# A change to a kernel

A Trainium2 kernel in Tile for eight cores. Each change is traced through the code before it is run; then its result is given, and at the end why.

## The inputs

From the reference program:

~~~python
D_MODEL = 1024
BATCH = 1
SEQ = 2048
DEPTH = 1
DEC_BATCH = 1
DEC_SEQ = 256
PAST_LEN = 128
MIX_WIDTH = D_MODEL
FNET_WIDTH = D_MODEL // 2
FNET_GROUPS = 4
FNET_GROUP_DIM = FNET_WIDTH // FNET_GROUPS
RET_WIDTH = MIX_WIDTH - FNET_WIDTH
RET_HEADS = 4
RET_HEAD_DIM = RET_WIDTH // RET_HEADS
D_FF = 4 * D_MODEL
CHUNK = 128
ROPE_BASE = 10000.0
EPS = 1e-6
N_MOD = 6
IN_WIDTH = FNET_WIDTH + 4 * RET_WIDTH
SPLITS = (FNET_WIDTH, FNET_WIDTH + RET_WIDTH, FNET_WIDTH + 2 * RET_WIDTH, FNET_WIDTH + 3 * RET_WIDTH)
DECAY_OFFSET_FWD = 0.0
DECAY_OFFSET_BWD = 0.5
kernel_name = "hymba_fnet_retnet_adaln_encoder"
_drawn_inputs = setup_float32
def setup_float32(seed: int = 0) -> dict:
    key = jax.random.key(0)
    ks = jax.random.split(key, 16)
    f32 = jnp.float32
    nrm = lambda k, shape, s: jax.random.normal(k, shape, f32) * s
    return {
        "x_prompt": nrm(ks[0], (BATCH, SEQ, D_MODEL), 1.0),
        "x_sample": nrm(ks[1], (DEC_BATCH, DEC_SEQ, D_MODEL), 1.0),
        "c_prompt": nrm(ks[2], (BATCH, D_MODEL), 1.0),
        "c_sample": nrm(ks[3], (DEC_BATCH, D_MODEL), 1.0),
        "ada_w": nrm(ks[4], (DEPTH, D_MODEL, N_MOD * D_MODEL), 0.5 * D_MODEL ** -0.5),
        "ada_b": nrm(ks[5], (DEPTH, N_MOD * D_MODEL), 0.02),
        "norm_mix": 1.0 + nrm(ks[6], (DEPTH, D_MODEL), 0.02),
        "w_in": nrm(ks[7], (DEPTH, D_MODEL, IN_WIDTH), D_MODEL ** -0.5),
        "w_fnet": nrm(ks[8], (DEPTH, FNET_GROUPS, FNET_GROUP_DIM, FNET_GROUP_DIM), FNET_GROUP_DIM ** -0.5),
        "w_out": nrm(ks[9], (DEPTH, MIX_WIDTH, D_MODEL), MIX_WIDTH ** -0.5),
        "norm_mlp": 1.0 + nrm(ks[10], (DEPTH, D_MODEL), 0.02),
        "w_mlp_in": nrm(ks[11], (DEPTH, D_MODEL, D_FF), D_MODEL ** -0.5),
        "w_mlp_out": nrm(ks[12], (DEPTH, D_FF, D_MODEL), D_FF ** -0.5),
        "norm_final": 1.0 + nrm(ks[13], (D_MODEL,), 0.02),
    }
def setup_float32(seed=0):
    import zlib
    import numpy as np
    out = dict(_drawn_inputs(seed))
    spreads = {}
    factors = {'norm_mix': 8.0, 'norm_mlp': 6.355, 'norm_final': 2.75}
    for name, (base, spread) in spreads.items():
        noise = np.random.default_rng([zlib.crc32(name.encode()), seed]).standard_normal(out[name].shape)
        drawn = base * np.exp(spread * noise) if base else spread * noise
        out[name] = __import__('jax').numpy.asarray(drawn.astype(out[name].dtype))
    for name, factor in factors.items():
        out[name] = (out[name] * factor).astype(out[name].dtype)
    return out
def setup_inputs():
    return {k: jnp.asarray(v).astype(jnp.bfloat16) for k, v in setup_float32(0).items()}
~~~

## The kernel

This version passes the check below.

~~~python
import math
import numpy as np
import ml_dtypes
import concourse.bass as bass
import concourse.tile as tile
from concourse import mybir
from concourse.libnrt import PhysicalAddress, get_dma_mask_from_physical, logical_to_physical_core_id
BF = mybir.dt.bfloat16
F32 = mybir.dt.float32
ACT = mybir.ActivationFunctionType
ALU = mybir.AluOpType
AX = mybir.AxisListType
SP_, SS_ = 2048, 256
D = 1024
EPS = 1e-6
GROUPS = [list(range(8))]
_AX8 = ("core_a", "core_b", "hbm")
def input_shard_spec():
    return {
        "x_sample": (None, _AX8, None),
    }
def _bf(a):
    return np.ascontiguousarray(np.asarray(a, np.float32)).astype(ml_dtypes.bfloat16)
def _tables():
    T = {}
    h = np.arange(4, dtype=np.float64)
    lgf = np.log1p(-np.exp2(-5.0 - h))
    lgb = np.log1p(-np.exp2(-5.5 - h))
    sc = 128.0 ** -0.5
    p = np.arange(128)
    a = 2 * np.pi * np.outer(p, p) / 128.0
    n = 1 / math.sqrt(128.0)
    T["cs"] = _bf(np.stack([np.cos(a) * n, -np.sin(a) * n], 1))
    diff = p[None, :] - p[:, None]
    m = np.where(diff[:, None] >= 0, np.exp(lgf[None, :, None] * np.maximum(diff, 0)[:, None]),
                 np.exp(lgb[None, :, None] * np.maximum(-diff, 0)[:, None])) * sc
    T["mask"] = _bf(m)
    chunk = np.stack([np.arange(8), 15 - np.arange(8)], 1).astype(np.float64)
    lam = 128 * (lgb - lgf)
    zf = np.broadcast_to(np.exp(lgf[None, :] * (127 - p)[:, None])[None, :, None], (8, 128, 2, 4))
    zb = np.exp(lgb * p[None, :, None, None] - lam * (16 - chunk)[:, None, :, None])
    T["zeta"] = _bf(np.stack([zf, zb], 3) * sc)
    xf = np.broadcast_to(np.exp(lgf[:, None] * (p + 1)[None])[None], (8, 4, 128)).reshape(8, 512)
    xb = np.exp(lgb[None, :, None, None] * (128 - p) + lam[None, :, None, None] * (15 - chunk)[:, None, :, None])
    xi = np.concatenate([xf, xb.reshape(8, 1024)], 1)[:, None]
    T["xi"] = _bf(np.broadcast_to(xi, (8, 128, 1536)))
    inv = 10000.0 ** (-np.arange(64) / 64.0)
    def rot(pos):
        ang = pos[..., None] * inv
        c, s = np.cos(ang), np.sin(ang)
        return np.stack([np.concatenate([c, c], -1), np.concatenate([-s, s], -1)], -2)
    pos = chunk[:, None, :] * 128 + p[None, :, None]
    T["rot"] = _bf(rot(pos))
    poss = np.arange(8)[:, None] * 32 + np.arange(32)[None]
    T["rots"] = _bf(rot(poss))
    s = np.arange(8)[None, :] * 128 + p[:, None]
    d = np.zeros((8, 128, 8, 4, 2, 33), np.float32)
    for r in range(8):
        for rho in range(4):
            k = 128 * r + 4 * np.arange(33) + rho
            an = 2 * np.pi * ((s[:, :, None] * k[None, None]) % 2048) / 2048.0
            d[r, :, :, rho, 0] = np.cos(an)
            d[r, :, :, rho, 1] = np.sin(an)
    d = d / math.sqrt(2048.0)
    T["dft"] = _bf(np.concatenate([d[:, :, 0:4, 0].reshape(8, 128, 264), d[:, :, 0:4, 2].reshape(8, 128, 264),
                                   d[:, :, :, 1::2].reshape(8, 128, 1056)], 2))
    s2 = 32 * (p[:, None] // 16) + 16 * np.arange(2)[None, :] + p[:, None] % 16
    ds_ = np.zeros((8, 128, 2, 2, 32), np.float32)
    ms = np.zeros((8, 128, 2, 4, 32), np.float32)
    for r in range(8):
        k = 32 * r + np.arange(32)
        an = 2 * np.pi * ((s2[:, :, None] * k) % 256) / 256.0
        ds_[r, :, :, 0] = np.cos(an)
        ds_[r, :, :, 1] = np.sin(an)
        df = k[None, None, :] - s2[:, :, None]
        ms[r] = np.where(df[:, :, None] >= 0, np.exp(lgf[None, None, :, None] * np.maximum(df, 0)[:, :, None]),
                         np.exp(lgb[None, None, :, None] * np.maximum(-df, 0)[:, :, None])) * sc
    T["dfts"] = _bf((ds_ / 16.0).reshape(8, 128, 2, 64))
    T["masks"] = _bf(ms.reshape(8, 128, 256))
    g = np.exp(lgf * 128)[np.arange(8) // 2]
    T["gam"] = np.ascontiguousarray(np.broadcast_to(g[:, None, None], (8, 128, 1))).astype(np.float32)
    return T
def kernel(tc, ins, outs):
    nc = tc.nc
    T = {k: nc.inline_tensor(v, name="tab_" + k) for k, v in _tables().items()}
    V, S, G, PE = nc.vector, nc.scalar, nc.gpsimd, nc.tensor
    MULT, ADD, SUB = ALU.mult, ALU.add, ALU.subtract
    DEP = mybir.DependencyInfo(mybir.DependencyClass.Sync, mybir.DependencyReason.DATA)
    SCHED = mybir.DependencyInfo(mybir.DependencyClass.NoSync, mybir.DependencyReason.SCHED_ONLY)
    triggers = []
    def exchange(pairs, stream, after=None, **pat):
        outs_ = [o for o, _ in pairs]
        with tc.collective(replica_groups=GROUPS, shared_outs=outs_, sems=1, stream=stream) as cc:
            (recv,) = cc.sems
            inc = 0
            for o, i in pairs:
                inc += cc.remote_dma_broadcast_einops(o, i, remote_sem=recv, **pat)
                if after is not None:
                    tc.add_manual_dep(cc.last_trigger.ins, after.ins.name, DEP)
                if triggers:
                    tc.add_manual_dep(cc.last_trigger.ins, triggers[-1].ins.name, SCHED)
                triggers.append(cc.last_trigger)
            cc.wait_inc(recv, inc, acquire=outs_)
    def route(arm, rank):
        mine = arm.logical % 8
        node = arm.node_id_4
        me = logical_to_physical_core_id(arm.logical, node)
        peer = logical_to_physical_core_id(arm.logical - mine + rank, node)
        pa = PhysicalAddress.from_phys(peer, node_id=node)
        return pa.pnc, pa.rid, get_dma_mask_from_physical(me, peer)
    def to_rank0(pairs, bufs):
        count = len(pairs(1))
        with tc.collective(replica_groups=GROUPS, shared_outs=bufs, sems=count, stream="out") as cc:
            for arm in tc.SwitchCoreId([mybir.EngineType.Pool], n=128):
                mine = arm.logical % 8
                if mine == 0:
                    cc.wait_entry_barrier(synchronizes=bufs)
                    inc = 0
                    for r in range(1, 8):
                        me = logical_to_physical_core_id(arm.logical, arm.node_id_4)
                        peer = logical_to_physical_core_id(arm.logical + r, arm.node_id_4)
                        inc += get_dma_mask_from_physical(peer, me).bit_count()
                    for recv, (o, _, whole) in zip(cc.sems, pairs(1)):
                        cc.wait_inc(recv, inc, acquire=[whole])
                else:
                    pnc, rid, mask = route(arm, 0)
                    for recv, (o, i, _) in zip(cc.sems, pairs(mine)):
                        cc.remote_dma(o, i, remote_sem=recv, pid=pnc, routing_id=rid, dma_engine_mask=mask)
    bulk = []
    def load(out, in_, after=None, lag=2):
        d = nc.sync.dma_start(out=out, in_=in_)
        if after is not None:
            tc.add_manual_dep(d.ins, after.ins.name, DEP)
        if len(bulk) >= lag:
            tc.add_manual_dep(d.ins, bulk[-lag].ins.name, DEP)
        bulk.append(d)
        return d
    ORD = {mybir.EngineType.PE, mybir.EngineType.DVE, mybir.EngineType.Activation, mybir.EngineType.SP}
    with (tc.sbuf_pool(name="A", bufs=1) as A, tc.psum_pool(name="ps", bufs=1) as PSP,
          tc.manual_schedule(engines=ORD)):
        def mm(shape=(128, 512), dt=F32):
            return PSP.tile(list(shape), dt, name="mm", tag="mm", bufs=5)
        def trp(shape):
            return PSP.tile(list(shape), BF, name="tr", tag="tr", bufs=2)
        def small(shape):
            return PSP.tile(list(shape), F32, name="sm", tag="sm", bufs=1)
        def sb(name, shape, dt=BF, tag=None, bufs=1):
            return A.tile(list(shape), dt, name=name, tag=tag or name, bufs=bufs)
        def ring(name, shape=(128, 8, 512)):
            return A.tile(list(shape), BF, name=name, tag="w", bufs=11)
        def sl(name):
            return T[name][bass.ds(pid, 1)].squeeze(0)
        adaw = ins["ada_w"][0].rearrange("(k p) n -> p k n", p=128)
        winv = ins["w_in"][0].rearrange("(k p) n -> p k n", p=128)
        adaA = sb("adaA", (128, 8, 256))
        craw = sb("craw", (16, 128))
        xp = sb("xp", (128, 2, 1024), tag="xp")
        xsm = sb("xsm", (32, 1024), tag="xsm")
        identb = sb("identb", (128, 128))
        S.preload_act_table_set("silu_and_others")
        win = [None] * 5
        win[0] = ring("win0")
        S.dma_start(out=win[0][:, 0:8:4, :], in_=winv[:, 0:8:4, 0:512])
        S.dma_start(out=craw[0:8, :], in_=ins["c_prompt"][0].rearrange("(k p) -> k p", p=128))
        S.dma_start(out=craw[8:16, :], in_=ins["c_sample"][0].rearrange("(k p) -> k p", p=128))
        graw = sb("graw", (56, 128))
        graw2 = sb("graw2", (16, 128))
        pid = nc.sync.partition_id()
        G.memset(identb[:], 0.0)
        G.affine_select(out=identb[:], in_=identb[:], compare_op=ALU.not_equal, fill=1.0, base=0,
                        pattern=[[-1, 128]], channel_multiplier=1)
        nc.sync.dma_start(out=adaA[:], in_=adaw[:, :, bass.ds(pid * 256, 256)])
        nc.sync.dma_start(out=xp[:, 0, :], in_=ins["x_prompt"][0][bass.ds(pid * 128, 128), :])
        nc.sync.dma_start(out=xp[:, 1, :], in_=ins["x_prompt"][0][bass.ds(pid * -128 + 1920, 128), :])
        nc.sync.dma_start(out=graw[8:56, :], in_=ins["ada_b"][0].rearrange("(k p) -> k p", p=128))
        nc.sync.dma_start(out=graw[0:8, :], in_=ins["norm_mix"][0].rearrange("(k p) -> k p", p=128))
        cs = sb("c_cs", (128, 2, 128))
        nc.sync.dma_start(out=cs[:], in_=T["cs"][:])
        wf = sb("c_wf", (128, 4, 128))
        nc.sync.dma_start(out=wf[:], in_=ins["w_fnet"][0].rearrange("g c d -> c g d"))
        load(win[0][:, 1:8:4, :], winv[:, 1:8:4, 0:512])
        nc.sync.dma_start(out=xsm[:], in_=ins["x_sample"][0])
        eps = sb("eps", (128, 1), F32)
        V.memset(eps[:], EPS)
        onesb = sb("onesb", (128, 512))
        V.memset(onesb[:], 1.0)
        cT = sb("cT", (128, 8, 32))
        V.memset(cT[:], 0.0)
        ssq = sb("ssq", (128, 5), F32)
        V.memset(ssq[:], 1.0)
        def warm(n, tag="mm", bufs=5):
            pw = PSP.tile([128, 512], F32, name="pw", tag=tag, bufs=bufs)
            for _ in range(n):
                PE.matmul(pw[:], lhsT=onesb[:, 0:128], rhs=onesb[:], start=True, stop=True)
        warm(8)
        csil = sb("csil", (16, 128))
        junk = sb("junk", (128, 1024), tag="rsq", bufs=2)
        S.activation(csil[:], craw[:], ACT.Silu)
        S.preload_act_table_set("natural_log_exp_and_others")
        pc = trp([128, 16])
        PE.transpose(pc[:], csil[:], identb[0:16, 0:16])
        V.tensor_copy(cT[:, :, 0:2], pc[:].rearrange("p (c k) -> p k c", c=2))
        def mods_mm(wt, Q, nm):
            pm = small([128, 128])
            for k in range(8):
                for q in range(Q):
                    PE.matmul(pm[q * 32:(q + 1) * 32, :], lhsT=cT[:, k, :], rhs=wt[:, k, q * 128:(q + 1) * 128],
                              start=(k == 0), stop=(k == 7), skip_group_check=True)
            mo = sb("mo" + nm, (128, 128))
            last = (S.copy if nm == "B" else V.tensor_copy)(mo[0:32 * Q], pm[0:32 * Q])
            mg = sb("mg" + nm, (8 * Q, 2, 128), tag="st" if nm == "A" else "adaA")
            exchange([(mg[:, c], mo[c:32 * Q:32, :]) for c in range(2)], "m" + nm, repeat="R q f -> S (R q) f")
            return mg, last
        def mods_t(mg, Q, bT, nm):
            pt = trp([128, 2, 8 * Q])
            for c in range(2):
                PE.transpose(pt[:, c, :], mg[:, c, :], identb[0:8 * Q, 0:8 * Q])
            mt = sb("mt" + nm, (128, 8 * Q, 2), F32)
            for c in range(2):
                V.tensor_tensor(mt[:, :, c], pt[:, c, :], bT, ADD)
            return mt
        xT = sb("xT", (128, 8, 288))
        hT = sb("hT", (128, 8, 288))
        dg = sb("dg", (128, 2, 128), tag="rt1", bufs=2)
        xns = sb("xns", (32, 1024), tag="xns")
        rawT = []
        def raw_t(t):
            pt = PSP.tile([128, 8, 128], BF, name="rawt", tag="sm", bufs=1) if t else mm((128, 8, 128), BF)
            for k in range(8):
                PE.transpose(pt[:, k, :], xp[:, t, k * 128:(k + 1) * 128], identb[:])
            rawT.append(pt)
        junk2 = sb("junk2", (128, 1024), tag="rsq", bufs=2)
        bia = sb("bia", (128, 2), F32)
        lnv = sb("lnv", (128, 3), F32)
        rstd = sb("rstd", (128, 3), F32)
        def rst(t, P=128):
            S.activation(lnv[0:P, t:t + 1], ssq[0:P, t:t + 1], ACT.Ln, bias=eps[0:P, :], scale=1.0 / D)
            S.activation(rstd[0:P, t:t + 1], lnv[0:P, t:t + 1], ACT.Exp, scale=-0.5)
        mgA, moA = mods_mm(adaA, 2, "A")
        gT = sb("gT", (128, 72), F32)
        for a in (2, 3):
            load(win[0][:, a:8:4, :], winv[:, a:8:4, 0:512], after=moA, lag=9)
        raw_t(0)
        xt_ = [mm((128, 2, 2, 128)) for _ in range(4)]
        warm(2, "tr", 2)
        pg = trp((128, 56))
        PE.transpose(pg[:], graw[:], identb[0:56, 0:56])
        for t in range(2):
            V.scalar_tensor_tensor(junk2[:, 0:512], xp[:, t, 0:512], 1.0, xp[:, t, 0:512], MULT, MULT,
                                   accum_out=ssq[:, t:t + 1])
            S.activation(junk[:, 512:1024], xp[:, t, 512:1024], ACT.Square, accum_out=ssq[:, 3 + t:4 + t])
            S.activation(bia[:, t:t + 1], ssq[:, 3 + t:4 + t], ACT.Identity, bias=eps[:], scale=1.0 / D)
        for t in range(2):
            S.activation(lnv[:, t:t + 1], ssq[:, t:t + 1], ACT.Ln, bias=bia[:, t:t + 1], scale=1.0 / D)
        S.activation(rstd[:, 0:2], lnv[:, 0:2], ACT.Exp, scale=-0.5)
        V.tensor_copy(gT[:, 0:56], pg[:])
        raw_t(1)
        S.copy(xT[:, :, 0:128], rawT[0][:])
        mtA = mods_t(mgA, 2, gT[:, 8:24], "A")
        for t in range(2):
            V.tensor_scalar(dg[:, t, :], identb[:], rstd[:, t:t + 1], None, MULT)
        cdw = sb("cdw", (128, 3, 4, 128))
        pcd = []
        for i in range(2):
            pcd.append(PSP.tile([128, 512], F32, name="pcd", tag="tr", bufs=2))
            PE.matmul(pcd[i][:], lhsT=cs[:, i, :], rhs=wf[:].rearrange("c g d -> c (g d)"), start=True, stop=True)
        G1 = sb("G1", (128, 8, 2), F32)
        V.scalar_tensor_tensor(G1[:], mtA[:, 8:16, :], 1.0, gT[:, 0:8].unsqueeze(2).to_broadcast([128, 8, 2]), ADD, MULT)
        for b in (0, 2, 1, 3):
            for t in range(2):
                for k in range(2):
                    f0 = (2 * b + k) * 128
                    PE.matmul(xt_[b][:, k, t, :], lhsT=xp[:, t, f0:f0 + 128], rhs=dg[:, t, :], start=True, stop=True)
        def mod1(eng, dst, src, k, c):
            if eng is S:
                S.activation(dst, src, ACT.Identity, bias=mtA[:, k, c:c + 1], scale=G1[:, k, c:c + 1])
            else:
                V.tensor_scalar(dst, src, G1[:, k, c:c + 1], mtA[:, k, c:c + 1], MULT, ADD)
        for k in (0, 4, 1, 5, 2, 6, 3, 7):
            mod1(S if k >= 4 else V, hT[:, k, 0:256], xt_[k // 2][:, k % 2].rearrange("p t i -> p (t i)"), k, 0)
        S.activation(junk[0:32, :], xsm[:], ACT.Square, accum_out=ssq[0:32, 2:3])
        rst(2, 32)
        V.tensor_copy(cdw[:, 0].rearrange("p g d -> p (g d)"), pcd[0][:])
        for i in (1, 2):
            V.tensor_scalar(cdw[:, i].rearrange("p g d -> p (g d)"), pcd[1][:], 1.0 if i == 1 else -1.0, None, MULT)
        V.tensor_scalar(xns[:], xsm[:], rstd[0:32, 2:3], None, MULT)
        win1a = []
        def loadw(i, lag=2):
            win[i] = ring(f"win{i}")
            for a in range(2):
                d = load(win[i][:, a * 4:a * 4 + 4, :], winv[:, a * 4:a * 4 + 4, i * 512:(i + 1) * 512],
                         lag=lag if a == 0 else 2)
                if i == 1:
                    win1a.append(d)
        def cst(name, shape, dt=BF, src=None):
            t = sb("c_" + name, shape, dt)
            nc.sync.dma_start(out=t[:], in_=src if src is not None else T[name][:])
            return t
        loadw(2, 4)
        rot = cst("rot", (128, 2, 2, 128), src=sl("rot"))
        rots = cst("rots", (32, 2, 128), src=sl("rots"))
        zeta = cst("zeta", (128, 2, 2, 4), src=sl("zeta"))
        nc.sync.dma_start(out=graw2[0:8, :], in_=ins["norm_mlp"][0].rearrange("(k p) -> k p", p=128))
        nc.sync.dma_start(out=graw2[8:16, :], in_=ins["norm_final"][:].rearrange("(k p) -> k p", p=128))
        zetaf = sb("zetaf", (128, 8), F32)
        V.tensor_copy(zetaf[:].rearrange("p (t h) -> p t h", t=2), zeta[:, :, 1, :])
        loadw(3)
        gam = cst("gam", (128, 1), F32, src=sl("gam"))
        loadw(1)
        loadw(4)
        dft_ = ring("dft", (128, 4096))
        load(dft_[:, 0:1584], sl("dft"))
        dfte = dft_[:, 0:528].rearrange("p (a c f) -> p a c f", a=2, c=4)
        dfto = dft_[:, 528:1584].rearrange("p (c a f) -> p c a f", c=8, a=2)
        mxt = ring("mxt", (128, 4096))
        load(mxt[:, 0:512], T["mask"][:].rearrange("p h i -> p (h i)"))
        load(mxt[:, 512:2048], sl("xi"), lag=3)
        mask = mxt[:, 0:512].rearrange("p (h i) -> p h i", h=4)
        xi = [mxt[:, 512:1024].rearrange("p (h i) -> p h i", h=4).unsqueeze(2).to_broadcast([128, 4, 2, 128]),
              mxt[:, 1024:2048].rearrange("p (h t i) -> p h t i", h=4, t=2)]
        dfts = cst("dfts", (128, 2, 64), src=sl("dfts"))
        masks = cst("masks", (128, 256), src=sl("masks"))
        adaB = ring("adaB", (128, 8, 512))
        adaB_loads = [(adaB[:, a:b, :], adaw[:, a:b, bass.ds(pid * 512 + 2048, 512)]) for a, b in ((0, 4), (4, 6), (6, 8))]
        load(*adaB_loads[1])
        load(*adaB_loads[0])
        woutv = ins["w_out"][0].rearrange("(k p) n -> p k n", p=128)
        wout, wout_loads = [], []
        for i in range(2):
            wout.append(ring(f"wout{i}"))
            for a in range(2):
                wout_loads.append((wout[i][:, a * 4:a * 4 + 4, :], woutv[:, a * 4:a * 4 + 4, i * 512:(i + 1) * 512]))
        u = sb("u", (128, 2, 2, 256))
        kr = sb("kr", (128, 2, 512))
        qr = sb("qr", (128, 2, 512), tag="xns")
        v = sb("v", (128, 2, 512), tag="xsm")
        sp = sb("sp", (32, 4, 512))
        def proj(i, t):
            ps = mm()
            for j, k in enumerate((0, 4, 1, 5, 2, 6, 3, 7)):
                PE.matmul(ps[:], lhsT=hT[:, k, t * 128:(t + 1) * 128], rhs=win[i][:, k, :],
                          start=(j == 0), stop=(j == 7))
            return ps
        def rotary(dst, src, cosb, sina, sinb, P, nm, E=V, ops=None):
            t1 = sb("rt1" + nm, (P, 4, 128), tag="rt1", bufs=2)
            t2 = sb("rt2" + nm, (P, 4, 2, 64), tag="rt2", bufs=2)
            s4 = src.rearrange("p (h z d) -> p h z d", h=4, z=2)
            todo = [
                (t1[:], src.rearrange("p (h d) -> p h d", h=4), cosb.unsqueeze(1).to_broadcast([P, 4, 128]), MULT),
                (t2[:, :, 0, :], s4[:, :, 1, :], sina.unsqueeze(1).to_broadcast([P, 4, 64]), MULT),
                (t2[:, :, 1, :], s4[:, :, 0, :], sinb.unsqueeze(1).to_broadcast([P, 4, 64]), MULT),
                (dst, t1[:].rearrange("p h d -> p (h d)"), t2[:].rearrange("p h z d -> p (h z d)"), ADD)]
            for args in todo:
                if ops is None:
                    E.tensor_tensor(*args)
                else:
                    ops.append(lambda args=args: E.tensor_tensor(*args))
        ug = sb("ug", (128, 2, 8, 2, 256), tag="big")
        S.copy(u[:, :, 0, :], proj(0, 0)[:].rearrange("p (z f) -> p z f", z=2))
        S.copy(u[:, :, 1, :], proj(0, 1)[:].rearrange("p (z f) -> p z f", z=2))
        pt2 = trp([128, 8, 32])
        for k in range(8):
            PE.transpose(pt2[:, k, :], xns[:, k * 128:(k + 1) * 128], identb[0:32, 0:32])
        exchange([(ug[:, 0], u[:, 0])], "u0", repeat="R p t f -> S p R t f")
        exchange([(ug[:, 1], u[:, 1])], "u1", after=win1a[0], repeat="R p t f -> S p R t f")
        ue = sb("ue", (128, 2, 8, 256))
        ulo = [ug[:, z, :, 0, :] for z in range(2)]
        uhi = [ug[:, z, 7::-1, 1, :] for z in range(2)]
        def ue_op(z):
            V.tensor_tensor(ue[:, z], ulo[z], uhi[z], ADD)
        uee = [ug[:, z, 0:4, 1, :] for z in range(2)]
        ueo = [ue[:, z, 0:4, :] for z in range(2)]
        def uo_op(z):
            V.tensor_tensor(ulo[z], ulo[z], uhi[z], SUB)
            for c in (0, 2):
                G.tensor_tensor(uee[z][:, c:c + 2], ue[:, z, c:c + 2], ue[:, z, 4 + c:6 + c], ADD)
            for c in (0, 2):
                G.tensor_tensor(ueo[z][:, c:c + 2], ue[:, z, c:c + 2], ue[:, z, 4 + c:6 + c], SUB)
        for k in range(8):
            mod1(V, hT[:, k, 256:288], pt2[:, k, :], k, 1)
        for t in range(2):
            raw = sb(f"rawk{t}", (128, 512), tag="raw", bufs=2)
            S.copy(raw[:], proj(2, t)[:])
            rotary(kr[:, t, :], raw[:], rot[:, t, 0, :], rot[:, t, 1, 0:64], rot[:, t, 1, 64:128], 128, f"k{t}")
            if t == 1:
                S.copy(xT[:, :, 128:256], rawT[1][:])
        pt = trp([128, 8, 32])
        for k in range(8):
            PE.transpose(pt[:, k, :], xsm[:, k * 128:(k + 1) * 128], identb[0:32, 0:32])
        S.copy(xT[:, :, 256:288], pt[:])
        pg = trp([128, 16])
        PE.transpose(pg[:], graw2[:], identb[0:16, 0:16])
        V.tensor_copy(gT[:, 56:72], pg[:])
        vz = sb("vz", (128, 2, 2, 512), tag="xp")
        for t in range(2):
            S.copy(v[:, t, :], proj(3, t)[:])
            if t:
                uo_op(0)
            else:
                ue_op(0)
            V.tensor_tensor(vz[:, t, 0, :].rearrange("p (h e) -> p h e", h=4),
                            v[:, t, :].rearrange("p (h e) -> p h e", h=4),
                            zeta[:, t, 0, :].unsqueeze(2).to_broadcast([128, 4, 128]), MULT)
            for h in range(4):
                S.activation(vz[:, t, 1, h * 128:(h + 1) * 128], v[:, t, h * 128:(h + 1) * 128], ACT.Copy,
                             scale=zetaf[:, t * 4 + h:t * 4 + h + 1])
        rawq = [sb(f"rawq{t}", (128, 512), tag="raw", bufs=2) for t in range(2)]
        def rotary_ops(t):
            ops = []
            rotary(qr[:, t, :], rawq[t][:], rot[:, t, 0, :], rot[:, t, 1, 0:64], rot[:, t, 1, 64:128], 128, f"q{t}",
                   ops=ops)
            return ops
        def rotary_q(t):
            for op in rotary_ops(t):
                op()
        def qk_t(src):
            pt = trp([128, 4, 2, 128])
            for t in range(2):
                for h in range(4):
                    PE.transpose(pt[:, h, t, :], src[:, t, h * 128:(h + 1) * 128], identb[:])
            return pt
        kT = sb("kT", (128, 4, 2, 128), tag="rsq", bufs=2)
        qT = sb("qT", (128, 4, 256))
        pkt = qk_t(kr)
        S.copy(kT[:], pkt[:])
        st = sb("st", (128, 8, 2, 2, 64))
        def states(t):
            for dr in range(2):
                pk = mm()
                for h in range(4):
                    PE.matmul(pk[:, h * 128:(h + 1) * 128], lhsT=kr[:, t, h * 128:(h + 1) * 128],
                              rhs=vz[:, t, dr, h * 128:(h + 1) * 128], start=True, stop=True)
                S.copy(st[:, :, t ^ dr, dr, :], pk[:].rearrange("p (s e) -> p s e", e=64))
        states(0)
        S.copy(rawq[0][:], proj(1, 0)[:])
        ue_op(1)
        rotary_q(0)
        uo_op(1)
        states(1)
        srx = sb("srx", (128, 8, 2, 2, 64), tag="adaA")
        exchange([(srx[:].rearrange("p r q a e -> p r (q a e)"), st[:].rearrange("p r q a e -> p r (q a e)"))], "s1",
                 rearrange="R p S f -> S p R f")
        pss = mm()
        order = [0, 2, 3, 1]
        for k in range(8):
            for gi, i in enumerate(order):
                PE.matmul(pss[gi * 32:(gi + 1) * 32, :], lhsT=hT[:, k, 256:288], rhs=win[i][:, k, :],
                          start=(k == 0), stop=(k == 7), skip_group_check=True)
        raws = sb("raws", (32, 2, 512))
        S.copy(raws[:, 0, :], pss[32:64, :])
        S.copy(sp[:, 0, :], pss[0:32, :])
        S.copy(sp[:, 2, :], pss[64:96, :])
        S.copy(raws[:, 1, :], pss[96:128, :])
        rotary(sp[:, 1, :], raws[:, 0, :], rots[:, 0, :], rots[:, 1, 0:64], rots[:, 1, 64:128], 32, "ks")
        sg_ = sb("sg_", (128, 2, 1536), tag="sg_")
        exchange([(sg_[:], sp[:, 0:3, :].rearrange("p a f -> p (a f)"))], "sg", repeat="R (a p) f -> S (R p) a f", sizes={"a": 2})
        sgv = sg_[:].rearrange("p a (x f) -> p a x f", x=3)
        S.copy(rawq[1][:], proj(1, 1)[:])
        pso = sb("pso", (128, 8, 2, 2, 64))
        V.memset(pso[:, 0, 0], 0.0)
        where = [(c, 0) if c < 8 else (15 - c, 1) for c in range(16)]
        side = rotary_ops(1)
        for (r, q), (r1, q1) in zip(where, where[1:]):
            scan_op = V.scalar_tensor_tensor(pso[:, r1, q1], pso[:, r, q], gam[:, 0:1], srx[:, r, q], MULT, ADD)
            if side:
                side.pop(0)()
        pst = sb("pst", (128, 8, 2, 2, 64), tag="s4a")
        exchange([(pst[:].rearrange("p r q a e -> p r (q a e)"), pso[:].rearrange("p r q a e -> p r (q a e)"))], "s2",
                 rearrange="R p S f -> S p R f")
        rotary(sp[:, 3, :], raws[:, 1, :], rots[:, 0, :], rots[:, 1, 0:64], rots[:, 1, 64:128], 32, "qs", G)
        kTs = sb("kTs", (128, 4, 2, 128), tag="raws")
        qTs = sb("qTs", (128, 4, 32))
        def sample_t():
            pt = trp([128, 4, 2, 128])
            for jc in range(2):
                for h in range(4):
                    PE.transpose(pt[:, h, jc, :], sgv[:, jc, 1, h * 128:(h + 1) * 128], identb[:])
            S.copy(kTs[:], pt[:])
            pt = trp([128, 4, 32])
            for h in range(4):
                PE.transpose(pt[:, h, :], sp[:, 3, h * 128:(h + 1) * 128], identb[0:32, 0:32])
            S.copy(qTs[:], pt[:])
        S.preload_act_table_set("silu_and_others")
        pid_a = nc.partition_id(engines=[mybir.EngineType.SP, mybir.EngineType.Activation])
        sgl = sb("sgl", (128, 4, 288))
        for m in range(4):
            ps = mm()
            for k in range(8):
                PE.matmul(ps[:, 0:288], lhsT=win[4][:, k, m * 128:(m + 1) * 128], rhs=hT[:, k, :],
                          start=(k == 0), stop=(k == 7))
            S.activation(sgl[:, m, :], ps[:, 0:288], ACT.Silu)
            if m == 2:
                pqt = qk_t(qr)
                S.copy(qT[:].rearrange("p h (t i) -> p h t i", t=2), pqt[:])
        S.preload_act_table_set("natural_log_exp_and_others")
        for i, (o, src) in enumerate(adaB_loads[2:] + wout_loads):
            load(o, src, after=scan_op if i == 0 else None, lag=3)
        wmiv = ins["w_mlp_in"][0].rearrange("(k p) n -> p k n", p=128)
        wmov = ins["w_mlp_out"][0].rearrange("(k p) n -> p k n", p=128)
        wmi, wmo = [], []
        for i in range(8):
            wmi.append(ring(f"wmi{i}"))
            load(wmi[i][:], wmiv[:, :, i * 512:(i + 1) * 512])
        for i in range(8):
            wmo.append(ring(f"wmo{i}", (128, 4, 1024)))
            load(wmo[i][:], wmov[:, i * 4:(i + 1) * 4, :])
        mixT = sb("mixT", (128, 8, 288))
        qx = sb("qx", (128, 2, 4, 256), tag="xp")
        for dr in range(2):
            (G if dr else V).tensor_tensor(qx[:, dr].rearrange("p h (t i) -> p h t i", t=2),
                                          qT[:].rearrange("p h (t i) -> p h t i", t=2), xi[dr], MULT)
        def rnorm_a(ps, P, nm):
            sq = sb("rsq" + nm, (P, 512), F32, tag="rsq", bufs=2)
            S.activation(sq[:], ps[0:P, :], ACT.Square)
            s1 = sb("rs1" + nm, (P, 4), F32, tag="rs1", bufs=3)
            V.tensor_reduce(s1[:], sq[:].rearrange("p (h e) -> p h e", h=4), AX.X, ADD)
            return ps, P, nm, s1
        def rnorm_b(st_):
            ps, P, nm, s1 = st_
            s2 = sb("rs2" + nm, (P, 4), F32, tag="rs2", bufs=3)
            S.activation(s2[:], s1[:], ACT.Ln, bias=eps[0:P, :], scale=1.0 / 128)
            s3 = sb("rs3" + nm, (P, 4), F32, tag="rs3", bufs=3)
            S.activation(s3[:], s2[:], ACT.Exp, scale=-0.5)
            rn = sb("rn" + nm, (P, 4, 128), tag="rn", bufs=3)
            V.tensor_tensor(rn[:], ps[0:P, :].rearrange("p (h e) -> p h e", h=4),
                            s3[:].unsqueeze(2).to_broadcast([P, 4, 128]), MULT)
            return rn
        PQ = sb("PQ", (128, 2304))
        PQ0, PQ1 = (PQ[:, t * 1024:t * 1024 + 1024].rearrange("p (g z k) -> p g z k", g=4, z=2) for t in range(2))
        PQs = PQ[:, 2048:2304].rearrange("p (g z k) -> p g z k", g=4, z=2)
        def fnet_half(ps, g, par):
            z, f0 = g // 2, g % 2 * 128
            blocks = ps[:, 0:264].rearrange("p (a f) -> p a f", a=4)
            if par:
                for c in range(8):
                    PE.matmul(blocks[:, 1::2, :], lhsT=ulo[z][:, c, f0:f0 + 128], rhs=dfto[:, c],
                              start=(c == 0), stop=(c == 7))
            else:
                for a, src in enumerate((uee, ueo)):
                    for c in range(4):
                        PE.matmul(blocks[:, 2 * a, :], lhsT=src[z][:, c, f0:f0 + 128], rhs=dfte[:, a, c],
                                  start=(c == 0), stop=(c == 3))
        def fnet_evac(ps, g):
            f = ps[:, 0:264].rearrange("p (a z m) -> p z m a", a=4, z=2)
            S.copy(PQ0[:, g].rearrange("p z (m a) -> p z m a", a=4), f[:, :, 0:32, :])
            base = ps[:, 0:264]
            dst = PQ1[:, g].rearrange("p z (n a) -> p z n a", a=4)
            src = bass.AP(base.tensor, base.offset + 229, [list(base.ap[0]), [33, 2], [-1, 32], [-66, 3]])
            V.tensor_copy(dst[:, :, :, 1:4], src)
            src = bass.AP(base.tensor, base.offset + 32, [list(base.ap[0]), [33, 2], [-1, 32]])
            V.tensor_copy(dst[:, :, :, 0], src)
        def fnet_dft(g):
            ps = mm()
            fnet_half(ps, g, 0)
            fnet_half(ps, g, 1)
            fnet_evac(ps, g)
        def fnet_sample():
            ps = mm((128, 4, 2, 32))
            for g in range(4):
                for jc in range(2):
                    PE.matmul(ps[:, g].rearrange("p z k -> p (z k)"), lhsT=sgv[:, jc, 0, g * 128:(g + 1) * 128],
                              rhs=dfts[:, jc, :], start=(jc == 0), stop=(jc == 1))
            S.copy(PQs, ps[:])
        def fnet_w(g):
            ps = mm()
            for lo, hi, src, w in ((0, 128, PQ0, 1), (128, 256, PQ1, 2), (256, 288, PQs, 1)):
                for z in range(2):
                    PE.matmul(ps[:, lo:hi], lhsT=cdw[:, w if z else 0, g, :], rhs=src[:, g, z, :],
                              start=(z == 0), stop=(z == 1))
            S.copy(mixT[:, g, :], ps[:, 0:288])
        sT = sb("sT", (128, 2, 4, 128), tag="u")
        for t in range(2):
            ps = mm((128, 4, 128))
            for h in range(4):
                PE.matmul(ps[:, h, :], lhsT=kT[:, h, t, :], rhs=qT[:, h, t * 128:(t + 1) * 128], start=True, stop=True)
            V.tensor_tensor(sT[:, t], ps[:], mask, MULT)
        def uo_half(g):
            fnet_half(psf[g], g, 1)
            fnet_evac(psf[g], g)
        psf = []
        for g in range(3):
            psf.append(mm())
            fnet_half(psf[g], g, 0)
        sample_t()
        for g in range(3):
            uo_half(g)
        pss = PSP.tile([128, 2, 4, 32], F32, name="pss", tag="tr", bufs=2)
        for jc in range(2):
            for h in range(4):
                PE.matmul(pss[:, jc, h, :], lhsT=kTs[:, h, jc, :], rhs=qTs[:, h, :], start=True, stop=True)
        sTs = sb("sTs", (128, 2, 4, 32))
        V.tensor_tensor(sTs[:], pss[:], masks[:].rearrange("p (a h i) -> p a h i", a=2, h=4), MULT)
        rns = []
        for t in range(2):
            ps = mm()
            for h in range(4):
                PE.matmul(ps[:, h * 128:(h + 1) * 128], lhsT=sT[:, t, h, :],
                          rhs=v[:, t, h * 128:(h + 1) * 128], start=(h == 0), stop=False, skip_group_check=True)
            for h in range(4):
                for dr in range(2):
                    PE.matmul(ps[:, h * 128:(h + 1) * 128], lhsT=qx[:, dr, h, t * 128:(t + 1) * 128],
                              rhs=pst[:, 2 * h:2 * h + 2, t ^ dr, dr, :], start=False, stop=(dr == 1),
                              skip_group_check=True)
            rns.append(rnorm_a(ps, 128, f"p{t}"))
        rn0 = rnorm_b(rns[0])
        mgB, _ = mods_mm(adaB, 4, "B")
        def rn_t(rn, P, lo):
            pt = trp([128, 4, P])
            for h in range(4):
                PE.transpose(pt[:, h, :], rn[:, h, :], identb[0:P, 0:P])
            V.tensor_tensor(mixT[:, 4:8, lo:lo + P], pt[:], sgl[:, :, lo:lo + P], MULT)
        ps = mm()
        for h in range(4):
            for jc in range(2):
                PE.matmul(ps[0:32, h * 128:(h + 1) * 128], lhsT=sTs[:, jc, h, :],
                          rhs=sgv[:, jc, 2, h * 128:(h + 1) * 128], start=(jc == 0), stop=(jc == 1))
        fnet_sample()
        rn1 = rnorm_b(rns[1])
        fnet_dft(3)
        fnet_w(0)
        rn_t(rn0, 128, 0)
        rss = rnorm_a(ps, 32, "s")
        fnet_w(1)
        rn_t(rn1, 128, 128)
        for g in range(2, 4):
            fnet_w(g)
        mtB = mods_t(mgB, 4, gT[:, 24:56], "B")
        gt1, sh2, gt2 = mtB[:, 0:8], mtB[:, 8:16], mtB[:, 24:32]
        G2 = sb("G2", (128, 8, 2), F32)
        V.scalar_tensor_tensor(G2[:], mtB[:, 16:24, :], 1.0, gT[:, 56:64].unsqueeze(2).to_broadcast([128, 8, 2]), ADD, MULT)
        rn2 = rnorm_b(rss)
        gdiag = sb("gdiag", (128, 8, 128), tag="u")
        def parts(lo, hi):
            if lo < 256:
                yield lo, min(hi, 256), 0
            if hi > 256:
                yield max(lo, 256), hi, 1
        def resid(dst, ps, base, gate, m, lo, hi):
            for a, b, c in parts(lo, hi):
                V.scalar_tensor_tensor(dst[:, m, a:b], ps[:, a - lo:b - lo], gate[:, m, c:c + 1], base[:, m, a:b],
                                       MULT, ADD)
        x1T = sb("x1T", (128, 8, 288), tag="hT")
        x2T = sb("x2T", (128, 8, 288), tag="PQ")
        h2T = sb("h2T", (128, 8, 288), tag="ue")
        aT = sb("aT", (128, 32, 288), tag="big")
        ys = []
        korder = [0, 1, 4, 5, 6, 7, 2, 3]
        fill = []
        def flush(n=99):
            for _ in range(min(n, len(fill))):
                fill.pop(0)()
        def w_out(lo, hi, first=None):
            n = hi - lo
            box, sqs = [], []
            pre = {}
            def some(m, js):
                if m not in pre:
                    pre[m] = mm()
                for j in js:
                    k = korder[j]
                    PE.matmul(pre[m][:, 0:n], lhsT=wout[m // 4][:, k, (m % 4) * 128:(m % 4 + 1) * 128],
                              rhs=mixT[:, k, lo:hi], start=(j == 0), stop=(j == 7))
            for m in range(8):
                some(m, range(8))
                if first and m == 4:
                    first()
                ps = pre[m]
                flush(({1: 2, 2: 1, 3: 2, 4: 2, 5: 2, 6: 2, 7: 2} if lo else {6: 1}).get(m, 0))
                resid(x1T, ps, xT, gt1, m, lo, hi)
                sq = sb(f"sq{lo}{m}", (128, n), tag="sq", bufs=6)
                sqs.append(sq)
                if lo:
                    G.tensor_tensor(sq[:], x1T[:, m, lo:hi], x1T[:, m, lo:hi], MULT)
                else:
                    S.activation(sq[:], x1T[:, m, lo:hi], ACT.Square)
                    for i in range(m - 2, m - 1 if m < 7 else 8):
                        if i > 0 and i % 4:
                            acc = sqs[i // 4 * 4]
                            V.tensor_tensor(acc[:], acc[:], sqs[i][:], ADD)
                def stat(sq=sq if lo else sqs[m // 4 * 4], m=m):
                    if not box:
                        box.append(small([128, n]))
                    PE.matmul(box[0][:], lhsT=onesb[:, 0:128], rhs=sq[:], start=(m == (0 if lo else 3)), stop=(m == 7))
                if lo or m % 4 == 3:
                    fill.append(stat)
            def norm():
                ln = sb(f"ln{lo}", (128, n), F32, tag="ln", bufs=2)
                S.activation(ln[:], box[0][:], ACT.Ln, bias=eps[:], scale=1.0 / D)
                rs = sb(f"rs{lo}", (128, n), tag="rs", bufs=2)
                S.activation(rs[:], ln[:], ACT.Exp, scale=-0.5)
                tmp = sb(f"tmp{lo}", (128, 8, n), tag="s4a")
                box.append(tmp)
                V.tensor_tensor(tmp[:], x1T[:, :, lo:hi], rs[:].unsqueeze(1).to_broadcast([128, 8, n]), MULT)
            def mod(k):
                for a, b, c in parts(lo, hi):
                    if lo == 0 and k % 4 != 2:
                        S.activation(h2T[:, k, a:b], box[1][:, k, a - lo:b - lo], ACT.Identity,
                                     bias=sh2[:, k, c:c + 1], scale=G2[:, k, c:c + 1])
                    else:
                        (G if c else V).tensor_scalar(h2T[:, k, a:b], box[1][:, k, a - lo:b - lo], G2[:, k, c:c + 1],
                                        sh2[:, k, c:c + 1], MULT, ADD)
            fill.append(norm)
            for k in range(8):
                fill.append(lambda k=k: mod(k))
        def mlp_in(lo, hi, m0, m1):
            n = hi - lo
            for m in range(m0, m1):
                ps = mm()
                for k in range(8):
                    PE.matmul(ps[:, 0:n], lhsT=wmi[m // 4][:, k, (m % 4) * 128:(m % 4 + 1) * 128],
                              rhs=h2T[:, k, lo:hi], start=(k == 0), stop=(k == 7))
                rl = sb(f"rl{lo}{m}", (128, n), tag="rl", bufs=3)
                S.activation(rl[:], ps[:, 0:n], ACT.Relu)
                V.tensor_tensor(aT[:, m, lo:hi], rl[:], rl[:], MULT)
                flush(2)
        def mlp_out(lo, hi, nm):
            n = hi - lo
            sqo = sb(f"sqo{nm}", (128, 8, n), tag=("xns", "xsm", "qT")["abc".index(nm)])
            box = []
            def acc(ps, m, k0, k1):
                for k in range(k0, k1):
                    PE.matmul(ps[:, 0:n], lhsT=wmo[k // 4][:, k % 4, m * 128:(m + 1) * 128], rhs=aT[:, k, lo:hi],
                              start=(k == 0), stop=(k == 31))
                    if m == 7 and k == 20:
                        flush(7)
                    if (m, k) == ((1, 8) if nm == "c" else (0, 24)):
                        flush()
            early = {}
            if nm == "a":
                for m in range(3):
                    early[m] = mm()
                    acc(early[m], m, 0, 28)
            for m in range(8):
                ps = early[m] if m in early else mm()
                acc(ps, m, 28 if m in early else 0, 32)
                resid(x2T, ps, x1T, gt2, m, lo, hi)
                V.tensor_tensor(sqo[:, m, :], x2T[:, m, lo:hi], x2T[:, m, lo:hi], MULT)
                def stat(m=m):
                    if m == 0:
                        box.append(small([n, 1]))
                    PE.matmul(box[0][:], lhsT=sqo[:, m, :], rhs=onesb[:, 0:1], start=(m == 0), stop=(m == 7))
                fill.append(stat)
            def part(i, w):
                py = mm((n, w)) if nm == "c" else PSP.tile([n, w], F32, name="py", tag="tr", bufs=2)
                for k in range(w // 128):
                    c = i * (w // 128) + k
                    PE.matmul(py[:, k * 128:(k + 1) * 128], lhsT=x2T[:, c, lo:hi], rhs=gdiag[:, c, :],
                              start=True, stop=True)
                return py
            def fin():
                ln = sb(f"fl{nm}", (n, 1), F32)
                S.activation(ln[:], box[0][:], ACT.Ln, bias=eps[0:n, :], scale=1.0 / D)
                rs = sb(f"fr{nm}", (n, 1), F32)
                S.activation(rs[:], ln[:], ACT.Exp, scale=-0.5)
                y = sb(f"y{nm}", (n, 2, 512), tag={"a": "st", "b": "pso", "c": "kr"}[nm])
                w = 256 if nm == "c" else 512
                yf = y[:].rearrange("p h f -> p (h f)")
                py = [part(i, w) for i in range(1024 // w)]
                for i in range(0, 1024 // w, 2):
                    S.activation(yf[:, i * w:i * w + w], py[i][:], ACT.Copy, scale=rs[:])
                    V.tensor_scalar(yf[:, i * w + w:i * w + 2 * w], py[i + 1][:], rs[:], None, MULT)
                ys.append((y, lo, hi))
            fill.append(fin)
        def late_t():
            rn_t(rn2, 32, 256)
        w_out(0, 128, late_t)
        w_out(128, 288)
        mlp_in(0, 128, 0, 12)
        for k in range(8):
            fill.append(lambda k=k: V.tensor_scalar(gdiag[:, k, :], identb[:], gT[:, 64 + k:65 + k], None, MULT))
        mlp_in(128, 288, 0, 12)
        mlp_in(0, 288, 12, 32)
        flush()
        mlp_out(0, 128, "a")
        mlp_out(128, 240, "b")
        mlp_out(240, 288, "c")
        flush()
        ga = [ring(f"ga{h}") for h in range(2)]
        gb = [ring("gb0"), sb("gb1", (128, 8, 512), tag="ue")]
        gc = sb("gc", (128, 3, 1024), tag="sg_")
        ya, yb, yc = (y for y, _, _ in ys)
        def pairs(r):
            out = []
            for h in range(2):
                out.append((ga[h][:, r, :], ya[:, h, :], ga[h][:, 1:8, :]))
            for h in range(2):
                out.append((gb[h][0:112, 7 - r, :], yb[:, h, :], gb[h][0:112, 0:7, :]))
            for h in range(2):
                hs = slice(h * 512, h * 512 + 512)
                p0 = 16 * (7 - r)
                q = 32 * (r % 4)
                both = [(gc[p0:p0 + 16, 0, hs], yc[0:16, h, :], gc[:, 0, hs]),
                        (gc[q:q + 32, 1 + r // 4, hs], yc[16:48, h, :], gc[:, 1:3, hs])]
                out += both
            return out
        to_rank0(pairs, [ga[0][:], ga[1][:], gb[0][:], gb[1][:], gc[:]])
        oa = outs[0][0][0:1024, :].rearrange("(r q) d -> q r d", q=128)
        ob = outs[0][0][1024:2048, :].rearrange("(r q) d -> q r d", q=128)
        oc = outs[0][0][1024:2048, :].rearrange("(r q) d -> r q d", q=128)
        o1 = outs[1][0]
        def last_store(h):
            hs = slice(h * 512, h * 512 + 512)
            prompt = [(oc[0:7, 112:128, hs], gc[0:112, 0, hs])]
            sample = [(o1[32:128, hs], gc[32:128, 1, hs]), (o1[128:256, hs], gc[:, 2, hs])]
            return [e.dma_start(out=o, in_=i) for e, (o, i) in zip((nc.sync, nc.sync, S), prompt + sample)]
        with tc.If(pid_a == 0):
            nc.sync.dma_start(out=oa[:, 0, :], in_=ya[:].rearrange("p h f -> p (h f)"))
            for h in range(2):
                nc.sync.dma_start(out=oa[:, 1:8, h * 512:h * 512 + 512], in_=ga[h][:, 1:8, :])
            nc.sync.dma_start(out=ob[0:112, 7, :], in_=yb[:].rearrange("p h f -> p (h f)"))
            for h in range(2):
                gbd = nc.sync.dma_start(out=ob[0:112, 0:7, h * 512:h * 512 + 512], in_=gb[h][0:112, 0:7, :])
            own = [S.dma_start(out=outs[0][0][2032:2048, :], in_=yc[0:16].rearrange("p h f -> p (h f)")),
                   S.dma_start(out=o1[0:32, :], in_=yc[16:48].rearrange("p h f -> p (h f)"))]
            own += last_store(0) + last_store(1)
            for d in own:
                tc.add_manual_dep(d.ins, gbd.ins.name, SCHED)
~~~

## The check

Each version is built for the chip and then run in the instruction-level simulator with its race detector on. The run must end, and the outputs must be finite and agree with the reference within bounds. A version can fail by a data race, a semaphore race, a deadlock, NaN or inf, wrong values, a read of memory that it has not written, or a refusal by the build. The simulator fills memory that was never written with NaN and refuses most reads of bytes that still belong to an earlier tile. Tile gives a tile its slot at its first write; tiles of one tag take their slots in the order in which the code first writes them, while other ready work may be reordered; a deadlock over slots is found when the kernel is built.

## Change 1, to the kernel above

~~~diff
--- before.py
+++ after.py
@@ -449,12 +449,12 @@
         raws = sb("raws", (32, 2, 512))
         S.copy(raws[:, 0, :], pss[32:64, :])
         S.copy(sp[:, 0, :], pss[0:32, :])
-        S.copy(sp[:, 2, :], pss[64:96, :])
+        S.copy(sp[:, 1, :], pss[64:96, :])
         S.copy(raws[:, 1, :], pss[96:128, :])
-        rotary(sp[:, 1, :], raws[:, 0, :], rots[:, 0, :], rots[:, 1, 0:64], rots[:, 1, 64:128], 32, "ks")
-        sg_ = sb("sg_", (128, 2, 1536), tag="sg_")
-        exchange([(sg_[:], sp[:, 0:3, :].rearrange("p a f -> p (a f)"))], "sg", repeat="R (a p) f -> S (R p) a f", sizes={"a": 2})
-        sgv = sg_[:].rearrange("p a (x f) -> p a x f", x=3)
+        rotary(sp[:, 2, :], raws[:, 0, :], rots[:, 0, :], rots[:, 1, 0:64], rots[:, 1, 64:128], 32, "ks")
+        sg_ = sb("sg_", (128, 2, 1024), tag="sg_")
+        exchange([(sg_[:], sp[:, 0:2, :].rearrange("p a f -> p (a f)"))], "sg", repeat="R (a p) f -> S (R p) a f", sizes={"a": 2})
+        sgv = sg_[:].rearrange("p a (x f) -> p a x f", x=2)
         S.copy(rawq[1][:], proj(1, 1)[:])
         pso = sb("pso", (128, 8, 2, 2, 64))
         V.memset(pso[:, 0, 0], 0.0)
@@ -468,14 +468,8 @@
         exchange([(pst[:].rearrange("p r q a e -> p r (q a e)"), pso[:].rearrange("p r q a e -> p r (q a e)"))], "s2",
                  rearrange="R p S f -> S p R f")
         rotary(sp[:, 3, :], raws[:, 1, :], rots[:, 0, :], rots[:, 1, 0:64], rots[:, 1, 64:128], 32, "qs", G)
-        kTs = sb("kTs", (128, 4, 2, 128), tag="raws")
         qTs = sb("qTs", (128, 4, 32))
         def sample_t():
-            pt = trp([128, 4, 2, 128])
-            for jc in range(2):
-                for h in range(4):
-                    PE.transpose(pt[:, h, jc, :], sgv[:, jc, 1, h * 128:(h + 1) * 128], identb[:])
-            S.copy(kTs[:], pt[:])
             pt = trp([128, 4, 32])
             for h in range(4):
                 PE.transpose(pt[:, h, :], sp[:, 3, h * 128:(h + 1) * 128], identb[0:32, 0:32])
@@ -489,6 +483,14 @@
                 PE.matmul(ps[:, 0:288], lhsT=win[4][:, k, m * 128:(m + 1) * 128], rhs=hT[:, k, :],
                           start=(k == 0), stop=(k == 7))
             S.activation(sgl[:, m, :], ps[:, 0:288], ACT.Silu)
+            if m == 0:
+                pt = trp([128, 4, 32])
+                for h in range(4):
+                    PE.transpose(pt[:, h, :], sp[:, 2, h * 128:(h + 1) * 128], identb[0:32, 0:32])
+                kTo = sb("kTo", (128, 128))
+                S.copy(kTo[:], pt[:].rearrange("p h j -> p (h j)"))
+                kTg = sb("kTg", (128, 8, 128), tag="st")
+                exchange([(kTg[:], kTo[:])], "kt", repeat="R p f -> S p R f")
             if m == 2:
                 pqt = qk_t(qr)
                 S.copy(qT[:].rearrange("p h (t i) -> p h t i", t=2), pqt[:])
@@ -587,7 +589,7 @@
         pss = PSP.tile([128, 2, 4, 32], F32, name="pss", tag="tr", bufs=2)
         for jc in range(2):
             for h in range(4):
-                PE.matmul(pss[:, jc, h, :], lhsT=kTs[:, h, jc, :], rhs=qTs[:, h, :], start=True, stop=True)
+                PE.matmul(pss[:, jc, h, :], lhsT=kTg[:, :, h * 32 + 16 * jc:h * 32 + 16 * jc + 16], rhs=qTs[:, h, :], start=True, stop=True)
         sTs = sb("sTs", (128, 2, 4, 32))
         V.tensor_tensor(sTs[:], pss[:], masks[:].rearrange("p (a h i) -> p a h i", a=2, h=4), MULT)
         rns = []
@@ -613,22 +615,22 @@
         for h in range(4):
             for jc in range(2):
                 PE.matmul(ps[0:32, h * 128:(h + 1) * 128], lhsT=sTs[:, jc, h, :],
-                          rhs=sgv[:, jc, 2, h * 128:(h + 1) * 128], start=(jc == 0), stop=(jc == 1))
+                          rhs=sgv[:, jc, 1, h * 128:(h + 1) * 128], start=(jc == 0), stop=(jc == 1))
+        rss = rnorm_a(ps, 32, "s")
         fnet_sample()
         rn1 = rnorm_b(rns[1])
         fnet_dft(3)
         fnet_w(0)
         rn_t(rn0, 128, 0)
-        rss = rnorm_a(ps, 32, "s")
         fnet_w(1)
+        fnet_w(2)
         rn_t(rn1, 128, 128)
-        for g in range(2, 4):
-            fnet_w(g)
+        rn2 = rnorm_b(rss)
+        fnet_w(3)
         mtB = mods_t(mgB, 4, gT[:, 24:56], "B")
         gt1, sh2, gt2 = mtB[:, 0:8], mtB[:, 8:16], mtB[:, 24:32]
         G2 = sb("G2", (128, 8, 2), F32)
         V.scalar_tensor_tensor(G2[:], mtB[:, 16:24, :], 1.0, gT[:, 56:64].unsqueeze(2).to_broadcast([128, 8, 2]), ADD, MULT)
-        rn2 = rnorm_b(rss)
         gdiag = sb("gdiag", (128, 8, 128), tag="u")
         def parts(lo, hi):
             if lo < 256:
@@ -665,23 +667,25 @@
                 if first and m == 4:
                     first()
                 ps = pre[m]
-                flush(({1: 2, 2: 1, 3: 2, 4: 2, 5: 2, 6: 2, 7: 2} if lo else {6: 1}).get(m, 0))
+                flush(({1: 2, 2: 1, 3: 2, 4: 2, 5: 2, 6: 2, 7: 1} if lo else {6: 1}).get(m, 0))
                 resid(x1T, ps, xT, gt1, m, lo, hi)
                 sq = sb(f"sq{lo}{m}", (128, n), tag="sq", bufs=6)
                 sqs.append(sq)
                 if lo:
                     G.tensor_tensor(sq[:], x1T[:, m, lo:hi], x1T[:, m, lo:hi], MULT)
+                    if m in (3, 5, 7):
+                        V.tensor_tensor(sqs[m - 3][:], sqs[m - 3][:], sqs[m - 2][:], ADD)
                 else:
                     S.activation(sq[:], x1T[:, m, lo:hi], ACT.Square)
                     for i in range(m - 2, m - 1 if m < 7 else 8):
                         if i > 0 and i % 4:
                             acc = sqs[i // 4 * 4]
                             V.tensor_tensor(acc[:], acc[:], sqs[i][:], ADD)
-                def stat(sq=sq if lo else sqs[m // 4 * 4], m=m):
+                def stat(sq=sqs[m - 1 if m in (1, 3, 5) else m] if lo else sqs[m // 4 * 4], m=m):
                     if not box:
                         box.append(small([128, n]))
-                    PE.matmul(box[0][:], lhsT=onesb[:, 0:128], rhs=sq[:], start=(m == (0 if lo else 3)), stop=(m == 7))
-                if lo or m % 4 == 3:
+                    PE.matmul(box[0][:], lhsT=onesb[:, 0:128], rhs=sq[:], start=(m == (1 if lo else 3)), stop=(m == 7))
+                if m in ((1, 3, 5, 6, 7) if lo else (3, 7)):
                     fill.append(stat)
             def norm():
                 ln = sb(f"ln{lo}", (128, n), F32, tag="ln", bufs=2)
~~~

### Trace

1. Hunks in order.
 - Sample projections: v goes to `sp[:, 1]` and rotated k to `sp[:, 2]`. `sg_` shrinks to (128, 2, 1024), the exchange sends `sp[:, 0:2]`, and `sgv` has x=2.
 - `sample_t`: `kTs` (tag "raws") and its eight transposes and copy go; the `qTs` part stays.
 - Gate loop at m == 0: a "tr" tile, a new `kTo`, a `kTg` on tag "st", and a new exchange "kt".
 - `pss`: stationary operand is a slice of `kTg`.
 - v operand becomes `sgv[:, jc, 1]`; `rss`, `fnet_w(2)` and `rn2` move.
 - `w_out` for lo=128: squares are paired on Vector, stats run at m 1, 3, 5, 6, 7, and the flush count at m=7 becomes 1.

2. Is the new slot order consistent? `order = [0, 2, 3, 1]` puts u at partitions 0:32 of `pss`, k at 32:64, v at 64:96 and q at 96:128. The copy from 64:96 to `sp[:, 1]` is v, and `raws[:, 0]` is k, rotated into `sp[:, 2]`. The source of "sg" is [32, 1024], and with a=2, p=16 it lands at partition 16R+p, block a, which is (128, 2, 1024). `fnet_sample` reads `sgv[:, jc, 0]` (u) and the v product reads x=1. No reader of x=2 or of `kTs` remains in the printed code.

3. Who writes `sp[:, 2]` before the new transposes? `rotary(sp[:, 2, :], ...)` on Vector, traced earlier. Its tensor add makes the tile dependency for Tensor. Each transpose takes [32, 128] with `identb[0:32, 0:32]` into `pt[:, h, :]` of [128, 32] bf16, which is the form used for `qTs`. `S.copy(kTo[:], ...)` gives kTo[d, h*32+j].

4. Do the key indices agree with the mask? "R p f -> S p R f" gives kTg[d, R, h*32+j], key 32R+j. The slice `kTg[:, :, h*32+16*jc : +16]` is [128, 8, 16], so output row 16R+i is key 32R+16jc+i. `s2 = 32*(p//16) + 16*jc + p%16` is the same number. For h=0, jc=0, row 17 is key 33 in both; for h=3, jc=1 the slice is 112:128, row 127 is key 255 in both. The v rows use the same order through "R (a p) f". Values match.

5. Is that operand legal? Dim 0 is 128 partitions, later dims step 128 and 1 elements. The Trainium skill's SBUF page lets later dims be element steps along the partition, with a 4-D layout, so two free dims fit. It is a new shape for a stationary operand here; the product is 128 columns, equal to the output's 128 partitions. Whether the builder demands one free dim is not printed, so a small doubt remains.

6. Tag "st", one slot: mgA, st, kTg, ya in first-write order. mgA is read by `mods_t` early. `st` is read by the "s1" send, and kTg is handed out by a collective with `shared_outs=outs_`. A peer may write only after this core's slot is released; the collective's barrier body is not printed, but `mgB` takes tag "adaA" after `srx` by the same tracked route. kTg is 8*128*2 = 2048 bytes in a 4096-byte slot. Its last readers are the `pss` matmuls, and `ya` is written only in `fin`. The `cc.wait_inc(recv, inc, acquire=outs_)` orders the landed data before those matmuls.

7. Can "kt" make a cycle? Its trigger follows "s2"'s and precedes "mB"'s. "s2" needs the scan, the scan needs `srx` and the side rotary needs `rawq[1]`; all of these are emitted before the gate loop. "kt" needs `kTo`, written by Scalar after the m=0 Silu. Tensor first needs kTg at `pss`, long after m=0 on every core. The Pool work between (`qs` rotary, `qx`) feeds later instructions and nothing "s2" or "kt" needs. "mB" comes after `pss`, and needs nothing from a later point. No cycle.

8. "tr" has two slots: kTo's `pt`, `pqt`, qTs's `pt`, `pss`. Each earlier one is copied out by Scalar before the next but one is written. Scalar's copies run in that same order, so none waits on a later instruction.

9. Space: `kTs` shared the 2048-byte "raws" slot, which `raws` itself keeps. "sg_" stays 6144 bytes because `gc` is 3*1024*2. Only `kTo` adds 256. Tags in bytes, tiny ones padded to 32:
 - w 90112; adaA, xp, st, sp, pso, s4a, rsq, rt1+rt2 at 4096 each = 32768;
 - xT, hT, mixT, PQ at 4608 = 18432; big 18432 (aT); ue 8192; sg_ 6144; xsm, xns, u, kr, raw, qT, raws at 2048 = 14336;
 - cdw 3072, rn 3072, sgl 2304, sq 1920, rl 1728, ln 1280, rs 640 = 14016;
 - cs, wf, onesb, cT, rot, rots, dfts, masks, sTs = 5888; identb, craw, graw, graw2, csil, moA, moB, qTs = 2048; the remaining small tiles about 1536.
 The total is near 211904, and 212160 with `kTo`, against about 208 KiB. It fits, narrowly.

10. Moved norms. `rnorm_a(ps, 32, "s")` now follows its matmuls directly; its "rsq" slot is freed by the p0 reduction, already on Vector. "rn" has three slots for rn0, rn1, rn2. `ps` in the five-slot "mm" tag is released sooner than before. `fnet_w(2)` and `fnet_w(3)` both still follow `fnet_dft(3)`, and `rn2` is defined before `late_t` uses it.

11. Could a stat read its sum before the Vector add is traced? `fill` enters `w_out(128, 288)` holding stat7, norm and eight mods, as the m=6 flush took stat3. Flush precedes append.
 - m=1 pops stat7, norm; s1 appended. m=2 pops mod0. m=3 pops mod1, mod2, then sqs[0]+=sqs[1], s3 appended.
 - m=4 pops mod3, mod4. m=5 pops mod5, mod6, then sqs[2]+=sqs[3], s5 appended.
 - m=6 pops mod7 and s1, after its add. m=7 pops only s3, after its add; then sqs[4]+=sqs[5], s7 appended.
 s5, s6, s7 are left for `mlp_in`. The count 1 at m=7 is what keeps s5 behind its add.

12. Coverage: s1, s3, s5 read sqs[0], sqs[2], sqs[4]; s6 and s7 read their own, all eight squares once. `start` is at m=1, the first emitted, `stop` at m=7. The "sm" bank was read by the first norm at m=1, before s1 at m=6. Default arguments bind at definition, so `sqs[m - 1]` is right.

13. "sq" slots: six. When sq6 needs one, sqs[1] is free after the m=3 add; sq7 can take sqs[3]'s or sqs[0]'s. None of these releases waits on sq6 or sq7. The lo=0 tiles end with stat7 at m=1. The added rounding is bf16 sums of two, less than lo=0's sums of four.

14. Leftover fill is s5, s6, s7, norm, eight mods: 12 entries, emptied by six flush(2) calls in `mlp_in(0, 128, 0, 12)`, before `mlp_in(128, ...)` reads h2T.

15. Weighing: no certain fault was met. The riskiest access is the peers' write of `kTg` into the former `st` slot, closed by `shared_outs` and `cc.wait_inc(recv, inc, acquire=outs_)`. Lesser doubts are the two-dim stationary operand and the thin space margin. The forecast is a pass.

Verdict before the run: it passes the check (chance of passing: 80 in 100).

### Result

The version was refused by the build.

~~~text
AssertionError: matmul: the stationary operand (lhsT) lowers to [[1024, 128], [128, 8], [1, 16]], which must be a [K, M] pattern with exactly one free dimension (got 3 dims including the partition dim); slice or rearrange lhsT so its free dims merge (the compiler back end: "RHS AP can only have one free dimension")
~~~

## Trying a fix

The build refuses the stationary operand of a matmul. Its pattern [[1024, 128], [128, 8], [1, 16]] is `kTg[:, :, h * 32 + 16 * jc:h * 32 + 16 * jc + 16]`, the line change 1 put into `pss`: 128 partitions 1024 elements apart, 8 ranks at step 128, 16 keys at step 1. Merging needs a rank step of 16 times the key step, and 16 is not 128. Step 5 left this open. This repair gives key i step 8 and keeps row 16R+i on key 32R+16jc+i, so that v and the mask still match. Storing each core's keys in `kTo` at column 8i+2h+jc does that before the exchange, with no further tile or copy. `pss` then reads columns 2h+jc, step 8. No other changed line has a two-free-dim stationary operand.

~~~diff
--- before.py
+++ after.py
@@ -489,5 +489,5 @@
                     PE.transpose(pt[:, h, :], sp[:, 2, h * 128:(h + 1) * 128], identb[0:32, 0:32])
                 kTo = sb("kTo", (128, 128))
-                S.copy(kTo[:], pt[:].rearrange("p h j -> p (h j)"))
+                S.copy(kTo[:].rearrange("p (i h a) -> p h a i", h=4, a=2), pt[:].rearrange("p h (a i) -> p h a i", a=2))
                 kTg = sb("kTg", (128, 8, 128), tag="st")
                 exchange([(kTg[:], kTo[:])], "kt", repeat="R p f -> S p R f")
@@ -590,5 +590,5 @@
         for jc in range(2):
             for h in range(4):
-                PE.matmul(pss[:, jc, h, :], lhsT=kTg[:, :, h * 32 + 16 * jc:h * 32 + 16 * jc + 16], rhs=qTs[:, h, :], start=True, stop=True)
+                PE.matmul(pss[:, jc, h, :], lhsT=kTg[:].rearrange("p r f -> p (r f)")[:, 2 * h + jc::8], rhs=qTs[:, h, :], start=True, stop=True)
         sTs = sb("sTs", (128, 2, 4, 32))
         V.tensor_tensor(sTs[:], pss[:], masks[:].rearrange("p (a h i) -> p a h i", a=2, h=4), MULT)
~~~

The flattened `kTg` slice has 128 columns at step 8, so one free dim remains; column 16R+i lies at 128R+8i+2h+jc, where the copy put that key. The copy's two sides both have shape [128, 4, 2, 16], and the sent block stays contiguous. No tile is added. The refusal stopped the build before slots and space were settled, so the narrow margin of step 9 and the extra collective are still untested. These weigh against an otherwise likely pass. Chance of passing: 77 in 100.

The patched version passed the check.

The run confirms that the flattened `kTg` slice is accepted as a stationary operand and that the interleaved key order gives right values; it also settles the space and the "kt" exchange in the build and the simulator. The patched version was not run on a chip. The patch cures the fault: it adds no tile, copy or wait and keeps all of change 1 but the two lines it rewrites. The printed code shows no second place to mend.

## Why change 1 failed

The deciding rule comes from the build's message: the free dims of a stationary operand must merge into one. The slice had this form for every pair of `h` and `jc`, so the refusal was certain.

In the kernel before the change, the same matmul took `kTs[:, h, jc, :]`, 128 neighbouring elements, and that protected it. The build refused the version, so no program existed to run.

The trace in hindsight. Step 5 went wrong. It wrote the right shape, "two free dims", and then argued "with a 4-D layout, so two free dims fit". That general operand layout on the SBUF page was taken to cover the stationary operand. The step left "a small doubt", which step 15 ranked as lesser. Step 15's "no certain fault was met" and its forecast of a pass rested on that and were wrong too.

The printed code pointed the other way. Its stationary operands, such as `kT[:, h, t, :]`, `kr[:, t, h * 128:(h + 1) * 128]` and `ulo[z][:, c, f0:f0 + 128]`, each have one free dim. Multi-dim patterns stand on the moving side, as in `pst[:, 2 * h:2 * h + 2, t ^ dr, dr, :]`. The Trainium skill's TensorE page, too, gives a single column step as a condition for the fast weight load. Neither proves the limit, but the new access was the only one of its kind.

Step 4's key arithmetic is right. The patched version keeps that key order and has the same space total, and it passed.

To carry over. When a change gives an ordinary matmul a new `lhsT`, write out its [step, count] list and check that the free dims merge into one. A pattern accepted as the moving operand shows nothing about the stationary one.
